# A change to a kernel

A Trainium2 kernel in raw Bass. Each change is traced through the code before it is run; then its result is given, and at the end why.

## The inputs

From the reference program:

~~~python
D_MODEL = 1024
BATCH = 1
SEQ = 256
DEPTH = 2
DEC_BATCH = 8
DEC_SEQ = 4
PAST_LEN = 2048
PAGE_SIZE = 128
RET_HEADS = 4
RET_DK = 64
RET_DV = 128
ML_HEADS = 4
ML_DH = 128
CONV_W = 4
RW_HEADS = 8
RW_DH = 64
RW_LORA_W = 64
RW_LORA_A = 64
RW_LORA_G = 128
RET_W = RET_HEADS * RET_DV
ML_W = ML_HEADS * ML_DH
RW_W = RW_HEADS * RW_DH
BRANCH_W = RET_W
N_BRANCH = 3
RW_COLS = 3 * RW_W + RW_LORA_W + RW_LORA_A + RW_LORA_G
IN_SPLITS = (RET_HEADS * RET_DK, RET_HEADS * RET_DK, RET_W, RET_W,
             ML_W, ML_W, ML_HEADS, ML_HEADS, ML_W,
             RW_COLS, N_BRANCH * D_MODEL)
RW_SPLITS = (RW_W, RW_W, RW_W, RW_LORA_W, RW_LORA_A, RW_LORA_G)
N_IN = sum(IN_SPLITS)
D_FF = 2816
N_EXPERTS = 8
TOP_K = 2
D_FF_EXPERT = 1408
N_DENSE = (DEPTH + 1) // 2
N_MOE = DEPTH // 2
CHUNK = 128
NORM_EPS = 1e-6
GN_EPS = 1e-5
RW_GN_EPS = 64e-5
ROPE_BASE = 10000.0
RW_DECAY_SCALE = 0.606531
kernel_name = 'hybrid_retention_mlstm_rwkv7_moe_step'
~~~

The reference program's inputs, by name, type and shape:

~~~text
x_prompt: float32 [1, 256, 1024]
x_sample: float32 [8, 4, 1024]
state_ret: float32 [2, 8, 4, 64, 128]
state_mlstm_C: float32 [2, 8, 4, 128, 128]
state_mlstm_n: float32 [2, 8, 4, 128]
state_mlstm_m: float32 [2, 8, 4]
state_mlstm_conv: float32 [2, 8, 3, 512]
state_rwkv: float32 [2, 8, 8, 64, 64]
state_rwkv_shift: float32 [2, 8, 1792]
norm_mix: float32 [2, 1024]
w_in: float32 [2, 1024, 7944]
ret_gn: float32 [2, 512]
ml_conv_w: float32 [2, 4, 512]
ml_conv_b: float32 [2, 512]
ml_wq: float32 [2, 4, 128, 128]
ml_wk: float32 [2, 4, 128, 128]
ml_bi: float32 [2, 4]
ml_bf: float32 [2, 4]
ml_gn: float32 [2, 512]
ml_skip: float32 [2, 512]
rw_mu: float32 [2, 1792]
rw_w0: float32 [2, 512]
rw_w2: float32 [2, 64, 512]
rw_a0: float32 [2, 512]
rw_a2: float32 [2, 64, 512]
rw_g2: float32 [2, 128, 512]
rw_kk: float32 [2, 512]
rw_ka: float32 [2, 512]
rw_rk: float32 [2, 512]
rw_gn_w: float32 [2, 512]
rw_gn_b: float32 [2, 512]
w_branch: float32 [2, 3, 512, 1024]
w_out: float32 [2, 1024, 1024]
norm_ffn: float32 [2, 1024]
ffn_w_gate: float32 [1, 1024, 2816]
ffn_w_up: float32 [1, 1024, 2816]
ffn_w_down: float32 [1, 2816, 1024]
moe_router: float32 [1, 1024, 8]
moe_w_gate: float32 [1, 8, 1024, 1408]
moe_w_up: float32 [1, 8, 1024, 1408]
moe_w_down: float32 [1, 8, 1408, 1024]
final_norm: float32 [1024]
~~~

## The kernel

This version passes the check below. Parts that the changes do not touch are left out, as marked.

~~~python
from contextlib import ExitStack
import concourse.bass as bass
import numpy as np
from concourse import mybir
F32 = mybir.dt.float32
ACT = mybir.ActivationFunctionType
ALU = mybir.AluOpType
AX_X = mybir.AxisListType.X
P = 128
DEPTH = 2
D = 1024
KT = D // P
TP, SB, ST = 256, 8, 4
# ... lines 14 to 17 left out
DK = 64
# ... lines 19 to 31 left out
NC = TP // CH + 1
NP4 = 4
NU = NC * NP4
PW = 2 * P + P + TS
RING = 4
# ... lines 37 to 40 left out
LEVELS = (2, 4, 8, 16, 32)
# ... lines 42 to 51 left out
for _n, _w in (("if", KT * 8), ("wq", 512), ("wk", 512), ("lora", 512), ("g2", 512), ("router", KT * NE)):
# ... lines 53 to 65 left out
def shape_constants():
# ... lines 67 to 105 left out
    put("joins", np.tile(np.concatenate([join(m) for m in LEVELS], 1), (2, 1)))
# ... lines 107 to 125 left out
PLAN_N = 2 * (NE + MAXEXTRA + 1) + 1
PC = {}
_at = 0
for _n, _w in (("tri", 128), ("iota", MAXB * MB), ("iotac", MAXB), ("first", PLAN_N), ("more", (MAXB - 1) * NE),
# ... lines 130 to 134 left out
def plan_constants():
# ... lines 136 to 143 left out
    first = np.zeros(PLAN_N)
    first[0:NE], first[-1] = np.arange(NE), NE
    put("first", first)
# ... lines 147 to 152 left out
def mixer_slabs():
    early = [("mx", 0), ("mx", 1), ("mv", 0), ("mv", 1), ("rq", 0), ("rk", 0), ("rv", 0), ("rv", 1), ("mo", 0),
             ("mo", 1), ("rg", 0), ("rg", 1)] + [("zrw", i) for i in range(7)]
    units = [("unit", (n, d)) for n in (1, 0, 2) for d in range(KT)]
    return early, units, [("out", j) for j in range(4)]
EARLY, UNITS, OUTS = mixer_slabs()
NSLAB = len(EARLY) + len(UNITS) + len(OUTS)
NEARLY_DONE = 2 * KT
class Signal:
    def __init__(self, sem, per_layer=1):
        self.sem, self.per = sem, per_layer
# ... lines 164 to 167 left out
        self.sem, self.whole, self.offset = whole.sem, whole, offset
    def __call__(self, layer, k=1):
        return self.whole(layer, self.offset + k)
class Turns:
# ... lines 172 to 178 left out
    def pass_over(self, n):
        for _ in range(n):
# ... lines 181 to 189 left out
    def after(self, passes, turns, padded=0):
        for k in range(turns):
            self.used[(self.turn + k) % RING] += passes
        self.turn += passes * (turns + padded)
GROUPS = ([("mx", j) for j in range(4)] + [("mi", 0), ("mf", 0)] + [("mv", j) for j in range(6)] +
          [("rq", j) for j in range(2)] + [("rk", j) for j in range(2)] + [("rv", j) for j in range(6)] +
# ... lines 196 to 209 stand in the diff
def piece_of(kind, j):
    if kind in ("mi", "mf"):
        return None, 0, False
# ... lines 213 to 215 left out
NPROJ = sum(not piece_of(*g)[2] for g in GROUPS)
def seq4(ap):
    return ap.rearrange("p (b t) -> p b t", t=ST)
def build(nc, a, o):
    with ExitStack() as ctx:
# ... lines 221 to 231 left out
        y_ret, y_ml = sb("y_ret", [P, 4, T]), sb("y_ml", [P, 4, T])
# ... lines 233 to 246 left out
        def at(start, *dims):
            n = int(np.prod(dims))
            assert start + n <= ARENA, (start, dims)
# ... lines 250 to 308 left out
        BK = at(17982, NP4, NC, 2 * CH)
        KR = at(20542, NP4, NC, 2 * CH)
        UV = at(23102, NC, 512)
        PL = at(25662, NP4, 4 + SB)
        rw_o = at(25710, 4, T)
        G = at(0, NC, 2, NP4 * P)
# ... lines 315 to 319 left out
        BKt = at(7680, NC, 512)
# ... lines 321 to 350 left out
        slot_fr = [sig(f"slab_used{s}") for s in range(RING)]
# ... lines 352 to 390 left out
        u_gate, u_sig, u_mul, u_add = sig("unit_gate", 24), sig("unit_sigmoid", 24), sig("unit_product", 24), sig("unit_sum", 24)
# ... lines 392 to 408 left out
        def _(sp):
            turns = Turns()
            def load(turns, src, width):
                s, n = turns.take()
                if not isinstance(n, int) or n > 0:
                    sp.wait_ge(slot_fr[s].sem, n)
# ... lines 415 to 462 left out
        def _(pe):
# ... lines 464 to 469 left out
            def norm(n):
# ... lines 471 to 476 left out
            def groups(l, first, end):
                for n in range(first, end):
# ... lines 479 to 481 left out
                    bank = ps[:, n % 4, :]
                    if kind in ("mi", "mf"):
# ... lines 484 to 486 left out
                        for k in range(KT):
                            last = mm(bank[0:NH, 0:T], lw[:, off + 8 * k:off + 8 * k + 4], xn[:, k, :],
# ... lines 489 to 491 left out
                    tokens = kind in ("mv", "rv")
                    piece, part, is_last = piece_of(kind, j)
                    if current[0] != (l, kind, piece):
                        current[0], current[1] = (l, kind, piece), slab(turns)
                    s = current[1]
                    for k in range(KT):
                        if tokens:
                            c0, m = TOK[part]
                            last = mm(bank[0:m, 0:256], xn[:, k, c0:c0 + m], ring[:, s, 256 * k:256 * k + 256],
                                      start=(k == 0), stop=(k == KT - 1))
                        else:
                            w0 = 256 * k + P * part
                            last = mm(bank[:, 0:T], ring[:, s, w0:w0 + P], xn[:, k, :],
                                      start=(k == 0), stop=(k == KT - 1))
                    if is_last:
                        last.then_inc(slot_fr[s].sem, 1)
# ... lines 508 to 539 left out
            def mlstm_head(l, h):
# ... lines 541 to 557 left out
                for bank, part in ((7, "num"), (4, "den")):
# ... lines 559 to 561 left out
                    mm(ps[:, bank, 0:TP], left(0), ml_PW[:, 0:TP], start=True, stop=False, skip_group_check=True)
                    mm(ps[:, bank, P:TP], left(1), ml_PW[:, TP:TP + P], start=False, stop=False,
                       skip_group_check=True)
                    last = mm(ps[:, bank, TP:T], left(2), ml_PW[0:TS, TP + P:PW], start=False, stop=False,
                              skip_group_check=True)
                    if part == "num":
                        for b in range(SB):
                            cs = slice(ST * b, ST * b + ST)
                            mm(ps[:, bank, TP + ST * b:TP + ST * b + ST], C0[:, b, h, :], qa[:, cs],
                               start=False, stop=(b == SB - 1), skip_group_check=True)
                    else:
                        mm(ps[:, bank, TP:T], C("ones", P), nq, start=False, stop=True,
# ... lines 574 to 608 left out
            def retention_scores(l, h):
# ... lines 610 to 614 left out
                bank, r = 4 + h % 2, slice(p0, p0 + DK)
                mm(ps[:, bank, 0:TP], qr[r, 2 + i, 0:P], qr[r, i, 0:TP], start=True, stop=True)
                mm(ps[:, bank, TP:TP + P], qr[r, 2 + i, P:TP], qr[r, i, P:TP], start=True, stop=True)
                mm(ps[0:TS, bank, TP + P:PW], qr[r, 2 + i, TP:T], qr[r, i, TP:T], start=True,
                   stop=True).then_inc(r_sc.sem, 1)
            def retention_values(l, h):
# ... lines 621 to 628 left out
                bank, w = 6 + h % 2, rpw[:, h % 2, :]
                mm(ps[:, bank, 0:TP], rvt[:, 0, P * h:P * h + P], w[:, 0:TP], start=True, stop=False,
                   skip_group_check=True)
                mm(ps[:, bank, P:TP], rvt[:, 1, P * h:P * h + P], w[:, TP:TP + P], start=False, stop=False,
                   skip_group_check=True)
                mm(ps[:, bank, TP:T], rvt[0:TS, 2, P * h:P * h + P], w[0:TS, TP + P:PW], start=False, stop=False,
                   skip_group_check=True)
                for b in range(SB):
                    last = mm(ps[:, bank, TP + ST * b:TP + ST * b + ST], S0_ret[r, b, i, :],
# ... lines 638 to 659 left out
            def rwkv_prepare(l):
                pe.wait_ge(*w_thl(l))
                pe.wait_ge(*hn_y(l, 2))
                for n in range(12):
                    which, j = n // 4, n % 4
                    if n >= 2:
                        pe.wait_ge(*w_lorae(l, n - 1))
                    r = (slice(0, DK), slice(DK, P), slice(0, P))[which]
# ... lines 668 to 683 stand in the diff
                        last = pe.transpose(ps[0:w, 2 + c % 2, P * j:P * j + P], zs[:, 8 + j, CH * c:CH * c + w],
                                            C("ident", P))
# ... lines 686 to 692 stand in the diff
                for c in range(NC):
                    for p in range(2):
                        n, r = 2 * c + p, slice(CH * p, CH * p + CH)
                        if n >= 4:
                            pe.wait_ge(*w_g1e(l, n - 3))
                        for j in range(NP4):
# ... lines 699 to 706 stand in the diff
                    if n >= 2:
                        pe.wait_ge(*w_g2e(l, n - 1))
                    for c in range(c0, min(c0 + 2, NC)):
                        for j in range(NP4):
                            at_ = 256 * (c - c0) + CH * j
# ... lines 712 to 717 stand in the diff
                pe.wait_ge(*w_g1e(l, 10))
                for m in range(len(LEVELS)):
                    for g in range(3):
# ... lines 721 to 728 left out
                    fill(l, 1)
                    for g in range(3):
                        us = range(8 * g, min(8 * g + 8, NU))
                        pe.wait_ge(*w_ye(l, 3 * m + g + 1))
                        for u in us:
# ... lines 734 to 750 stand in the diff
                        last = pe.transpose(ps[:, 2 + c, P * j:P * j + P], BK[:, j, c, :], C("ident", P))
                    last.then_inc(w_bt.sem, 1)
            def head_cols(h):
                return slice(CH * h, CH * h + CH)
            def rwkv_chunk(l, c):
                sample = c == NC - 1
# ... lines 757 to 760 left out
                if sample:
# ... lines 762 to 772 left out
                if not sample:
# ... lines 774 to 782 left out
                if sample:
# ... lines 784 to 786 left out
                    last.then_inc(w_ct.sem, 1)
                else:
                    for j in range(NP4):
# ... lines 790 to 802 stand in the diff
                        last = mm(ps[:, 4, P * j:P * j + P], BKt[:, c, P * j:P * j + P], UV[:, c, P * j:P * j + P],
                                  start=True, stop=True)
                    last.then_inc(w_s.sem, 1)
                for h in range(2 * NP4):
                    j, p = h // 2, h % 2
                    last = mm(ps[CH * p:CH * p + CH, obank, CH * j:CH * j + CH], UV[:, c, head_cols(h)],
# ... lines 809 to 814 stand in the diff
                    if b >= 2:
                        pe.wait_ge(*w_sta(l, b - 1))
                    for j in range(NP4):
# ... lines 818 to 856 stand in the diff
                base = 24 * l + NEARLY_DONE
                with pe.Fori(0, 2) as i:
                    inner = turns.loop(i, 4)
                    s = [0] * 4
                    for k in range(4):
                        s[k] = slab(inner)
                        pe.wait_ge(u_sig.sem, i * 4 + (base + k - 3))
                        unit_gate(l, s[k], k, 0, KT)
                    pe.wait_ge(*rw_y(l))
                    for k in range(4):
                        pe.wait_ge(u_mul.sem, i * 4 + (base + k - 1))
                        unit_branch(s[k], 4 + k % 2, y_rw)
                turns.after(2, 4)
                pe.wait_ge(*u_add(l, 24))
                for d in range(KT):
# ... lines 872 to 879 left out
                    last.then_inc((slot_fr[s] if d % 2 else f_out).sem, 1)
            def route():
# ... lines 882 to 902 left out
                for bank, src in ((6, ex), (7, posn)):
                    for i, (c0, m) in enumerate(TOK):
                        last = pe.transpose(ps[0:NE, bank, c0:c0 + m], src[0:m, i, :], C("ident", m, m))
# ... lines 906 to 933 left out
            def experts():
# ... lines 935 to 941 left out
                with pe.Fori(0, npass) as i:
# ... lines 943 to 945 left out
                    for f in range(FT):
# ... lines 947 to 950 left out
                        for w in range(2):
# ... lines 952 to 955 left out
                            last.then_inc((slot_fr[s] if w else g_done).sem, 1)
                    pe.wait_ge(sc_e.sem, i * KT + KT)
                    gather(i + 1)
                    for f in range(FT):
# ... lines 960 to 968 left out
                        if f % 2 == 1 or f == FT - 1:
                            last.then_inc(slot_fr[s].sem, 1)
# ... lines 971 to 973 left out
            def feed_forward():
                with pe.Fori(0, NDENSE) as e:
                    inner = turns.loop(e, FT + KT, 1)
                    for f in range(FT):
                        s = slab(inner)
                        pe.wait_ge(h_done.sem, e * FT + (f + (2 if f < 2 else 1)))
                        for w in range(2):
# ... lines 981 to 984 left out
                            last.then_inc((slot_fr[s] if w else g_done).sem, 1)
                    for d in range(KT):
# ... lines 987 to 993 left out
                        last.then_inc(slot_fr[s].sem, 1)
                turns.after(NDENSE, FT + KT, 1)
            pe.wait_ge(ld_con.sem, 64)
            for l in range(DEPTH):
                norm(2 * l)
# ... lines 999 to 1018 left out
                    retention_values(l, h)
                    groups(l, AT_RET + h, AT_RET + h + 1)
                retention_state(l)
# ... lines 1022 to 1028 stand in the diff
                rwkv_tokens(l)
                for c in range(NC):
                    rwkv_chunk(l, c)
                rwkv_sample_state(l)
# ... lines 1033 to 1036 left out
                norm(2 * l + 1)
# ... lines 1038 to 1042 left out
            norm(2 * DEPTH)
        @block.scalar
        def _(act):
# ... lines 1046 to 1052 left out
            def norm(n):
                if n == 0:
                    act.wait_ge(ld_x.sem, 16)
                elif n % 2 == 1:
                    act.wait_ge(*x_mix(n // 2, 8))
                    act.wait_ge(st_rw.sem, 32 * (n // 2 + 1))
                elif n == 2:
# ... lines 1060 to 1064 left out
            def projections(l, first, end):
                for n in range(first, end):
                    kind, j = GROUPS[n]
                    piece, part, is_last = piece_of(kind, j)
                    if piece is not None and current[0] != (l, kind, piece):
                        current[0] = (l, kind, piece)
                        current[1:] = turns.take()
                    if is_last:
                        act.wait_ge(slot_fr[current[1]].sem, current[2] + 1)
                    else:
                        act.wait_ge(*proj(l, sum(not piece_of(*g)[2] for g in GROUPS[:n + 1])))
# ... lines 1076 to 1080 left out
                    elif kind == "zrw":
# ... lines 1082 to 1084 left out
                    elif kind in ("mi", "mf"):
                        w = 0 if kind == "mi" else 1
                        last = A(rows[0:NH, w, :], src[0:NH, :], ACT.Identity, bias=gate_bias[:, l, w:w + 1])
                    elif kind in ("mv", "rv"):
                        m = TOK[part][1]
                        dst = (mvt if kind == "mv" else rvt)[0:m, part, 256 * piece:256 * piece + 256]
                        last = A(dst, ps[0:m, n % 4, 0:256], ACT.Copy)
                    elif kind in ("rq", "rk"):
                        last = A(rqk[:, j + (2 if kind == "rk" else 0), :], src, ACT.Copy,
                                 scale=1.0 if kind == "rq" else DK ** -0.5)
                    elif kind == "mo":
                        last = A(y_ml[:, j, :], src, ACT.Sigmoid)
                    else:
                        last = A(y_ret[:, j, :], src, ACT.Silu)
                    last.then_inc(evac.sem, 1)
            def head_norm(q, src, sq):
# ... lines 1101 to 1110 stand in the diff
                A(rows[0:NH, 2, :], rows[0:NH, 2, :], ACT.Ln, bias=1.0).then_inc(u_exp.sem, 1)
                projections(l, AT_GATES, AT_KEYS)
                act.wait_ge(*lf_ok(l))
                A(rows[0:NH, 3, :], rows[0:NH, 3, :], ACT.Exp)
# ... lines 1115 to 1147 left out
            def rwkv_prepare(l):
# ... lines 1149 to 1153 left out
                for n in range(12):
                    which, j = n // 4, n % 4
                    act.wait_ge(*w_lora(l, n + 1))
                    src = ps[:, 4 + n % 2, 0:T]
                    if which == 2:
                        last = A(rw_g[:, j, :], src, ACT.Copy)
                    else:
# ... lines 1161 to 1169 stand in the diff
                A(rw_e1, rw_e1, ACT.Exp).then_inc(w_E.sem, 1)
                for c in range(NC):
                    act.wait_ge(*w_vt(l, c + 1))
                    if c == 0:
# ... lines 1174 to 1181 stand in the diff
                        n = min(8, NU - 8 * g)
                        act.wait_ge(*w_y(l, 3 * m + g + 1))
                        A(Yc[:, 8 * g:8 * g + n, :], ps[:, 2 + g, 0:CH * n].rearrange("p (a b) -> p a b", a=n),
                          ACT.Copy).then_inc(w_ye.sem, 1)
                    if m < len(LEVELS) - 1:
                        for q in (0, 2, 4):
                            act.wait_ge(*w_t(l, 5 * m + q + 1))
# ... lines 1189 to 1202 stand in the diff
                        A(CX, ps[:, 7, 0:256].rearrange("p (j q n) -> p j q n", j=4, q=2), ACT.Copy)\
                            .then_inc(w_cxe.sem, 1)
                    act.wait_ge(*w_u(l, c + 1))
                    A(UV[0:CH, c, :], ps[0:CH, 3, :], ACT.Copy).then_inc(w_ue.sem, 1)
                    if c < NC - 1:
# ... lines 1208 to 1219 stand in the diff
                    A(gate[:, u % 2, :], ps[:, 0, 0:T], ACT.Sigmoid).then_inc(u_sig.sem, 1)
            def closing(l):
                base = 24 * l + NEARLY_DONE
# ... lines 1223 to 1259 left out
            for l in range(DEPTH):
                norm(2 * l)
# ... lines 1262 to 1272 left out
                projections(l, AT_STATE, AT_MLNORM)
                head_norm(3 * l, ml_o, ml_sq)
                projections(l, AT_MLNORM, AT_RET)
# ... lines 1276 to 1286 stand in the diff
                closing(l)
                norm(2 * l + 1)
                if l == 0:
# ... lines 1290 to 1292 left out
            norm(2 * DEPTH)
        @block.vector
        def _(dve):
# ... lines 1296 to 1305 left out
            def end(ap, n):
                return ap.unsqueeze(len(ap.shape)).broadcast_to(list(ap.shape) + [n])
            def norm(n):
# ... lines 1309 to 1317 left out
            def head_norm(q, src, sq, n, eps, finish):
# ... lines 1319 to 1321 left out
                for j in range(4):
                    dve.wait_ge(hn_v.sem, 4 * q + j + 1)
                    last = TSC(sq[:, j, :], ps[:, 4 + j, 0:T], 1.0 / n, eps, MUL, ADD)
# ... lines 1325 to 1331 stand in the diff
                dve.wait_ge(ld_hist.sem, 32 * (l + 1))
                dve.memset(mxp[:, :, 0:XPAD], 0.0)
                dve.memset(z[:, :, 0:1], 0.0)
# ... lines 1335 to 1365 left out
            def mlstm_gates(l):
# ... lines 1367 to 1378 left out
                m0b = end(m0[:, l, :], ST)
# ... lines 1380 to 1394 left out
            def mlstm_keys(l):
                dve.wait_ge(*mqk_e(l, 11))
                for i, (_, m) in enumerate(TOK):
                    v = mkt[0:m, i, :].rearrange("p (h e) -> p h e", h=NH)
                    last = TT(v, v, end(gwc[0:m, 8 * i + 4:8 * i + 8], P), MUL)
                last.then_inc(kdec_ok.sem, 1)
            def mlstm_head(l, h):
# ... lines 1402 to 1406 left out
                n0v = end(n0.rearrange("p (b h) -> p b h", b=SB)[:, :, h], ST)
# ... lines 1408 to 1434 left out
            def update(l, b):
                link(TT(C0[:, b, :, :], C0[:, b, :, :], end(aL[:, b, :], P), MUL))
# ... lines 1437 to 1439 left out
            def mlstm_finish(l):
# ... lines 1441 to 1447 left out
                TT(y_ml[:, :, :], ml_o, y_ml[:, :, :], MUL).then_inc(hn_y.sem, 1)
            def retention(l):
# ... lines 1450 to 1458 left out
                for i, (_, m) in enumerate(TOK):
# ... lines 1460 to 1462 left out
                    TT(dst, src, end(C("kdec", NH, m, NH * i), DK), MUL).then_inc(r_ktd.sem, 1)
# ... lines 1464 to 1484 left out
            def retention_finish(l):
# ... lines 1486 to 1489 left out
                TT(y_ret[:, :, :], ret_o, y_ret[:, :, :], MUL).then_inc(hn_y.sem, 1)
            def rwkv_prepare(l):
                dve.wait_ge(st_ml.sem, 64 * (l + 1))
                dve.wait_ge(*evac(l, NG))
                dve.tensor_copy(shift_out[:, :, 0:1], z[:, :, TP:TP + 1])
# ... lines 1495 to 1503 stand in the diff
                    TT(d, b[:, :, 0:ST], b[:, :, 1:], SUB)
                    last = STT(zs[:, j, 0:TP], zs[:, j, 0:TP], V(l, "mu", j), z[:, j, 1:1 + TP], MUL, ADD)
                link(last)
# ... lines 1507 to 1509 left out
                last.then_inc(w_zs.sem, 1)
                dve.wait_ge(*w_zs(l))
                for j in range(4):
# ... lines 1513 to 1519 stand in the diff
                link(last)
                link(STT(rw_kp, rw_e2, 1.0, zs[:, 4:8, :], ADD, MUL))
                for j in range(4):
# ... lines 1523 to 1529 left out
                unit_sums(l, "square")
                dve.wait_ge(*w_ssq(l))
                link(TT(rw_kk, rw_kk, rw_e1, MUL))
                dve.wait_ge(st_ret.sem, 32 * (l + 1))
# ... lines 1534 to 1539 stand in the diff
                link(last)
                TT(rw_e2, rw_e1, rw_lw, SUB).then_inc(w_F.sem, 1)
# ... lines 1542 to 1547 stand in the diff
                        out = dst[:, j, 0:NC - 1, CH * q:CH * q + CH]
                        TT(out, x[:, j, 0:TP].rearrange("p (c s) -> p c s", c=NC - 1),
                           y[:, j, 0:TP].rearrange("p (c s) -> p c s", c=NC - 1), MUL)
                    return TT(dst[:, :, NC - 1, CH * q:CH * q + TS], x[:, :, TP:T], y[:, :, TP:T], MUL)
                blocks(KR, 0, rw_kk, rw_e2)
                blocks(KR, 1, zs[:, 0:4, :], rw_e1)
                blocks(BK, 0, rw_a, rw_lw)
                blocks(BK, 1, rw_kp, rw_lw)
# ... lines 1556 to 1563 stand in the diff
                    for p in range(2):
                        n = 2 * c + p
                        dve.wait_ge(*w_g1(l, n + 1))
# ... lines 1567 to 1574 stand in the diff
                    r = slice(CH * p, CH * p + CH)
                    dve.wait_ge(*w_g2(l, n + 1))
                    for c in range(c0, min(c0 + 2, NC)):
                        src = ps[r, 6 + n % 2, 256 * (c - c0):256 * (c - c0) + 256].rearrange("p (j e) -> p j e", j=4)
                        mask = con[r, CON["a_p" if c < NC - 1 else "a_s"]:][:, 0:CH]
# ... lines 1580 to 1582 left out
                for p in range(2):
                    r = slice(CH * p, CH * p + CH)
                    m0_, m0t = con[0:CH, CON["join0"]:][:, 0:CH], con[r, CON["join0t"]:][:, 0:CH]
                    for c in range(NC):
                        TT(Xc[r, 4 * c:4 * c + 4, :],
# ... lines 1588 to 1598 stand in the diff
                        n = min(8, NU - 8 * g)
                        us = slice(8 * g, 8 * g + n)
                        dve.wait_ge(*w_p(l, 3 * m + g + 1))
# ... lines 1602 to 1604 left out
                    if m < len(LEVELS) - 1:
                        for q in (1, 3):
                            dve.wait_ge(*w_t(l, 5 * m + q + 1))
# ... lines 1608 to 1614 stand in the diff
                dve.wait_ge(*w_sz(l))
            def rwkv_chunks(l):
                for c in range(NC):
                    dve.wait_ge(*w_r(l, c + 1))
                    if c == NC - 1:
# ... lines 1620 to 1632 left out
                        last = TT(Sbd[r, :, dg], Sbd[r, :, dg], src, ADD)
                    link(last)
                    for p in range(2):
# ... lines 1636 to 1652 stand in the diff
                link(TT(S0bd[:, b, :, :], S0bd[:, b, :, :], src, ADD))
                TT(S0bd[:, b, :, :], S0bd[:, b, :, :], end(PL[:, :, 4 + b], P), MUL).then_inc(w_sta.sem, 1)
            def rwkv_finish(l):
                for j in range(4):
                    last = STT(rw_o[:, j, :], rw_o[:, j, :], V(l, "gn_w", j), rw_sq[:, j, :], MUL, MUL)
                link(last)
                for j in range(4):
                    last = STT(rw_o[:, j, :], rw_o[:, j, :], V(l, "gn_b", j), rw_bv[:, j, :], ADD, ADD)
# ... lines 1661 to 1670 stand in the diff
                    g, m = gate[:, u % 2, :], mixed[:, u % KT, :]
                    TT(m if u < KT else g, ps[:, 1, 0:T], g, MUL).then_inc(u_mul.sem, 1)
                    dve.wait_ge(*u_mul(l, u + 1))
                    if u < KT:
                        dve.sem_inc(u_add.sem, 1)
                    else:
                        TT(m, m, g, ADD).then_inc(u_add.sem, 1)
            def closing(l):
                base = 24 * l + NEARLY_DONE
                with dve.Fori(0, 2) as i:
                    inner = turns.loop(i, 4)
                    for k in range(4):
                        s, used = inner.take()
                        dve.wait_ge(u_sig.sem, i * 4 + (base + k + 1))
                        dve.wait_ge(slot_fr[s].sem, used + 1)
# ... lines 1686 to 1690 left out
                for d in range(KT):
# ... lines 1692 to 1694 left out
                    else:
                        dve.wait_ge(slot_fr[s].sem, used + 1)
                    TT(X[:, d, :], X[:, d, :], ps[:, 6 + d % 2, 0:T], ADD).then_inc(x_mix.sem, 1)
            def route():
# ... lines 1699 to 1718 left out
                link(TT(cum, cum, end(cnt, NE), ALU.is_le))
# ... lines 1720 to 1726 left out
                TT(ex, ex, end(cnt2, NE), MUL)
# ... lines 1728 to 1742 left out
                dve.tensor_copy(draft[0:1, :], PCON("first", PLAN_N, 1))
# ... lines 1744 to 1773 left out
            def experts():
# ... lines 1775 to 1782 left out
                with dve.Fori(0, npass) as i:
# ... lines 1784 to 1788 left out
                    for f in range(FT):
# ... lines 1790 to 1798 left out
                        dve.wait_ge(slot_fr[s].sem, used + 1)
# ... lines 1800 to 1803 left out
                    dve.wait_ge(slot_fr[s].sem, used + 1)
                    dve.tensor_copy(yg[:, 512:D], ps[:, 7, :]).then_inc(yg_d.sem, 1)
                scattered(npass)
            def feed_forward():
                with dve.Fori(0, NDENSE) as e:
                    inner = turns.loop(e, FT + KT, 1)
                    for f in range(FT):
                        s, used = inner.take()
                        dve.wait_ge(s_done.sem, e * FT + (f + 1))
                        dve.wait_ge(slot_fr[s].sem, used + 1)
                        TT(hid[:, f, :], ps[:, 2 * (f % 3) + 1, 0:T], sil[:, f % 3, :], MUL).then_inc(h_done.sem, 1)
                    for d in range(KT):
                        s, used = inner.take()
                        dve.wait_ge(slot_fr[s].sem, used + 1)
# ... lines 1818 to 1824 left out
            for l in range(DEPTH):
                turns.pass_over(len(EARLY))
                norm(2 * l)
# ... lines 1828 to 1845 left out
                norm(2 * l + 1)
# ... lines 1847 to 1851 left out
            norm(2 * DEPTH)
        @block.gpsimd
        def _(pool):
            for l in range(DEPTH):
# ... lines 1856 to 1882 left out
                pool.memset(UV[CH:P, NC - 1, :], 0.0).then_inc(w_zuv.sem, 1)
                for k, t in enumerate((BK, KR)):
                    pool.wait_ge(*w_zuv(l, 2 + k))
                    v = t[:, :, NC - 1, :].rearrange("p j (q s) -> p j q s", q=2)[:, :, :, TS:]
                    pool.memset(v, 0.0).then_inc(w_zuv.sem, 1)
                pool.wait_ge(*so_ok(l))
                pool.dma_start(o["shift"][l], shift_out[:, :, :]).then_inc(st_small.sem, 16)
# ... lines 1890 to 1901 left out
def kernel(**inputs):
# ... lines 1903 to 1924 left out
    first = {"rq": 0, "rk": 256, "rv": 512, "rg": 1024, "mx": 1536, "mv": 2048, "mo": 2568, "zrw": 3080}
# ... lines 1926 to 1928 left out
    for n, (kind, j) in enumerate(EARLY + UNITS + OUTS):
# ... lines 1930 to 1934 left out
        elif kind == "out":
            mix[:, n] = w_out[..., 256 * j:256 * j + 256].reshape(DEPTH, P, SLOT)
        else:
            c0 = first[kind] + 256 * j
# ... lines 1939 to 1941 left out
    cut = lambda w: w.reshape(-1, KT, P, FT, P).transpose(0, 3, 2, 1, 4).reshape(-1, P, KT * P)
# ... lines 1943 to 1965 left out
    shapes = {"y": (P, KT, T), "conv": (DEPTH, P, 4, 27), "shift": (DEPTH, P, ZT, 9), "m": (DEPTH, NH, 9),
# ... lines 1967 to 1983 left out
    shift = r["shift"].transpose(0, 3, 2, 1).reshape(DEPTH, 9, -1)
# ... lines 1985 to 1989 left out
    out = (y[:TP].reshape(1, TP, D), y[TP:].reshape(SB, ST, D), ret_p, C_p, n_p, m_p, conv_p, rw_p, shift[:, 0:1],
           ret_s, C_s, n_s, m_s, conv_s, rw_s, shift[:, 1:])
    return tuple(_np.ascontiguousarray(v) for v in out)
~~~

## The check

Each version is built for the chip and then run in the instruction-level simulator with its race detector on. The run must end, and the outputs must be finite and agree with the reference within bounds. A version can fail by a data race, a semaphore race, a deadlock, NaN or inf, wrong values, a read of memory that it has not written, or a refusal by the build. The simulator fills memory that was never written with NaN and refuses most reads of bytes that still belong to an earlier tile.

## Change 1, to the kernel above

~~~diff
--- before.py
+++ after.py
@@ -196,14 +196,16 @@
           [("mo", j) for j in range(4)] + [("rg", j) for j in range(4)] + [("zrw", j) for j in range(ZT)])
 NG = len(GROUPS)
 AT_CONV, AT_GATES, AT_KEYS, AT_HEADS, AT_STATE, AT_MLNORM, AT_ROTATE, AT_RET, AT_RSTATE = 12, 13, 15, 18, 30, 34, 36, 38, 42
-PLACES = [("norm0", 3), ("norm1", 3), ("shift0", 3), ("shift1", 3), ("square", 3), ("decay0", 3), ("decay1", 3),
-          ("gram0", 3), ("gram1", 3)] + [(f"invert{m}", 3) for m in range(len(LEVELS))] + [("chunks", 6)]
-assert sum(n for _, n in PLACES) == 3 * NEARLY_DONE
-def units_at(place):
+PLACES = [("norm", 24), ("shift", 24), ("lora", 10), ("square", 12), ("bonus", 24), ("pre", 12), ("gram", 6), ("first", 24)]
+PLACES += [(f"invert{m}", 6) for m in range(len(LEVELS) - 1)] + [("tokens", 2)]
+PLACES += [(f"chunk{c}", 4) for c in range(NC - 1)] + [("samples", 14)]
+PRODUCTS = KT + 4
+assert sum(n for _, n in PLACES) == PRODUCTS * NEARLY_DONE, sum(n for _, n in PLACES)
+def units_at(place, product):
     first = 0
     for name, n in PLACES:
         if name == place:
-            return range(first // 3, (first + n) // 3)
+            return [u for u in range(NEARLY_DONE) if first < PRODUCTS * u + product <= first + n]
         first += n
 def through(kind):
     return 1 + max(n for n, g in enumerate(GROUPS) if g[0] == kind)
@@ -668,16 +670,19 @@
                     off = LW["g2" if which == 2 else "lora"] + P * j
                     mm(ps[:, 4 + n % 2, 0:T], lw[r, off:off + P], (lora_g if which == 2 else lora_in)[r, :],
                        start=True, stop=True).then_inc(w_lora.sem, 1)
+                    if n >= 2:
+                        fill(l, 1)
                 pe.wait_ge(*w_lorae(l, 12))
                 pe.wait_ge(*w_sq(l))
                 for j in range(4):
                     mm(ps[:, 4 + j, 0:T], C("ones64", P), rw_e1[:, j, :], start=True, stop=True)\
                         .then_inc(w_ss.sem, 1)
-                fill(l)
+                fill(l, 12)
                 pe.wait_ge(*w_rk(l))
                 for j in range(4):
                     mm(ps[:, 4 + j, 0:T], C("ones64", P), rw_e2[:, j, :], start=True, stop=True)\
                         .then_inc(w_bo.sem, 1)
+                fill(l, 24)
                 for c in range(NC):
                     w = CH if c < NC - 1 else TS
                     for j in range(4):
@@ -686,7 +691,7 @@
                     last.then_inc(w_vt.sem, 1)
                     if 1 <= c < NC - 1:
                         pe.wait_ge(*w_vte(l, c))
-                fill(l, 6)
+                fill(l, 12)
                 pe.wait_ge(*w_vte(l, 5))
             def rwkv_gram(l):
                 pe.wait_ge(*w_pre(l))
@@ -699,8 +704,8 @@
                             last = mm(ps[:, 2 + n % 4, P * j:P * j + P], BK[r, j, c, :], KR[r, j, c, :],
                                       start=True, stop=True)
                         last.then_inc(w_g1.sem, 1)
-                        if n in (3, 7):
-                            fill(l)
+                        if n >= 4:
+                            fill(l, 1)
                 for n in range(6):
                     p, c0 = n % 2, 2 * (n // 2)
                     r = slice(CH * p, CH * p + CH)
@@ -712,6 +717,7 @@
                             last = mm(ps[r, 6 + n % 2, at_:at_ + CH], KR[r, j, c, 0:CH], BK[r, j, c, 0:CH],
                                       start=True, stop=True)
                     last.then_inc(w_g2.sem, 1)
+                fill(l, 24)
             def rwkv_invert(l):
                 pe.wait_ge(*w_x0(l))
                 pe.wait_ge(*w_g2e(l, 6))
@@ -734,17 +740,19 @@
                             last = mm(ps[:, 5 + g, CH * (u - 8 * g):CH * (u - 8 * g) + CH], Xbd[:, u, :],
                                       Yc[:, u, :], start=True, stop=True)
                         last.then_inc(w_p.sem, 1)
-                    fill(l, 1)
                     if m < len(LEVELS) - 1:
                         for q in range(5):
+                            if q == 4:
+                                fill(l, 3)
                             pe.wait_ge(*w_pe(l, 3 * m + q // 2 + 1))
                             for k in range(4):
                                 u = 4 * q + k
                                 last = pe.transpose(ps[0:CH, 2 + q, P * k:P * k + P], Xc[:, u, :],
                                                     C("ident", P))
                             last.then_inc(w_t.sem, 1)
-                    fill(l, 1)
+                        fill(l, 2)
             def rwkv_tokens(l):
+                fill(l, 1)
                 pe.wait_ge(*w_pe(l, 15))
                 for c in range(NC):
                     for j in range(NP4):
@@ -790,13 +798,14 @@
                         last = mm(ps[:, obank, CH * j:CH * j + CH], Sbd[:, j, :], KR[:, j, c, CH:2 * CH],
                                   start=(j == 0), stop=False, skip_group_check=True)
                     last.then_inc(w_oc.sem, 1)
-                fill(l, 1)
                 pe.wait_ge(*w_rn(l, c + 1))
                 for h in range(2 * NP4):
                     j, p = h // 2, h % 2
                     last = mm(ps[0:CH, 3, head_cols(h)], XT[0:CH, NP4 * c + j, CH * p:CH * p + CH],
                               Rn[0:CH, head_cols(h)], start=True, stop=True)
                 last.then_inc(w_u.sem, 1)
+                if not sample:
+                    fill(l, 1)
                 pe.wait_ge(*w_ue(l, c + 1))
                 if not sample:
                     for j in range(NP4):
@@ -809,6 +818,8 @@
                               G[:, c, p, P * j + CH:P * j + P], start=(sample and h < 2), stop=True,
                               skip_group_check=True)
                 last.then_inc(w_ob.sem, 1)
+                if not sample:
+                    fill(l, 3)
             def rwkv_sample_state(l):
                 for b in range(SB):
                     pe.wait_ge(*w_kb(l, b + 1))
@@ -818,39 +829,40 @@
                         last = mm(ps[:, 3 + b % 2, P * j:P * j + P], KBm[b % 2][:, P * j:P * j + P],
                                   UV[:, NC - 1, P * j:P * j + P], start=True, stop=True)
                     last.then_inc(w_st.sem, 1)
-                    if b == 1:
-                        fill(l, 1)
+                    if b < SB - 1:
+                        fill(l, 2)
             def unit_gate(l, s, bank, k0, k1):
                 for k in range(k0, k1):
                     last = mm(ps[:, bank, 0:T], ring[:, s, P * k:P * k + P], xn[:, k, :], start=(k == 0),
                               stop=(k == KT - 1))
                 if k1 == KT:
                     last.then_inc(u_gate.sem, 1)
-            def unit_branch(s, bank, y):
-                for k in range(4):
+            def unit_branch(s, bank, y, k0=0, k1=4):
+                for k in range(k0, k1):
                     last = mm(ps[:, bank, 0:T], ring[:, s, P * (KT + k):P * (KT + k) + P], y[:, k, :],
                               start=(k == 0), stop=(k == 3))
-                last.then_inc(slot_fr[s].sem, 1)
+                if k1 == 4:
+                    last.then_inc(slot_fr[s].sem, 1)
             filled = [0, 0]
-            def fill(l, pieces=3):
-                for _ in range(pieces):
-                    u, piece = filled[0] // 3, filled[0] % 3
-                    if piece == 0:
+            def fill(l, products):
+                for _ in range(products):
+                    u, k = filled[0] // PRODUCTS, filled[0] % PRODUCTS
+                    if k == 0:
                         filled[1] = slab(turns)
                         if u == 0:
                             pe.wait_ge(*evac(l, NG))
                         else:
                             pe.wait_ge(*u_sig(l, u))
-                        unit_gate(l, filled[1], 0, 0, 4)
-                    elif piece == 1:
-                        unit_gate(l, filled[1], 0, 4, KT)
-                    else:
+                    if k == KT:
                         if u % KT == 0:
                             pe.wait_ge(*hn_y(l, 1 + u // KT))
                         if u > 0:
                             pe.wait_ge(*u_add(l, u))
-                        unit_branch(filled[1], 1, (y_ml, y_ret)[u // KT])
-                    filled[0] = (filled[0] + 1) % (3 * NEARLY_DONE)
+                    if k < KT:
+                        unit_gate(l, filled[1], 0, k, k + 1)
+                    else:
+                        unit_branch(filled[1], 1, (y_ml, y_ret)[u // KT], k - KT, k - KT + 1)
+                    filled[0] = (filled[0] + 1) % (PRODUCTS * NEARLY_DONE)
             def closing(l):
                 pe.wait_ge(*u_sig(l, NEARLY_DONE))
                 pe.wait_ge(*u_add(l, NEARLY_DONE))
@@ -1022,7 +1034,7 @@
                 pe.wait_ge(*r_ssa(l, 8))
                 pe.wait_ge(*r_spe(l))
                 head_norm(3 * l + 1, ret_o, ret_sq, C("cent128", P), C("ones", P))
-                fill(l, 12)
+                fill(l, 48)
                 rwkv_prepare(l)
                 rwkv_gram(l)
                 rwkv_invert(l)
@@ -1101,10 +1113,11 @@
                 for j in range(4):
                     act.wait_ge(hn_x.sem, 4 * q + j + 1)
                     A(sq[:, j, :], src[:, j, :], ACT.Square).then_inc(hn_s.sem, 1)
-                if q % 3 == 1:
-                    unit_gates(q // 3, "norm0")
                 act.wait_ge(*hn_r(0, q + 1))
                 A(sq, sq, ACT.Sqrt).then_inc(hn_q.sem, 1)
+                if q % 3 == 1:
+                    unit_gates(q // 3, "norm")
+                    unit_gates(q // 3, "shift")
             def mlstm_gates(l):
                 act.wait_ge(*u_abs(l))
                 link(A(rows[0:NH, 2, :], rows[0:NH, 2, :], ACT.Exp, scale=-1.0))
@@ -1161,9 +1174,11 @@
                         last = A((rw_lw, rw_a)[which][:, j, :], src, ACT.Sigmoid,
                                  bias=V(l, ("w0", "a0")[which], j))
                     last.then_inc(w_lorae.sem, 1)
+                unit_gates(l, "lora")
                 unit_gates(l, "square")
                 act.wait_ge(*w_ssr(l))
                 A(rw_e1, rw_e1, ACT.Sqrt).then_inc(w_ssq.sem, 1)
+                unit_gates(l, "bonus")
                 act.wait_ge(*w_F(l))
                 A(rw_e2, rw_e2, ACT.Exp)
                 A(rw_lw, rw_e1, ACT.Exp, scale=-1.0)
@@ -1174,8 +1189,7 @@
                         act.wait_ge(*w_zuv(l, 4))
                     w = CH if c < NC - 1 else TS
                     A(UV[CH:CH + w, c, :], ps[0:w, 2 + c % 2, :], ACT.Copy).then_inc(w_vte.sem, 1)
-                for place in ("decay0", "decay1"):
-                    unit_gates(l, place)
+                unit_gates(l, "pre")
             def rwkv_invert(l):
                 for m in range(len(LEVELS)):
                     for g in range(3):
@@ -1189,14 +1203,14 @@
                             src = ps[0:CH, 2 + q, :].rearrange("p (a b) -> p a b", a=4)
                             A(Xbd[0:CH, 4 * q:4 * q + 4, 0:CH], src[:, :, 0:CH], ACT.Copy)
                             A(Xbd[CH:P, 4 * q:4 * q + 4, CH:P], src[:, :, CH:P], ACT.Copy).then_inc(w_te.sem, 1)
-                    unit_gates(l, f"invert{m}")
+                        unit_gates(l, f"invert{m}")
+                unit_gates(l, "tokens")
                 act.wait_ge(*w_pe(l, 15))
                 A(XT[0:CH, :, 0:CH], Xc[0:CH, :, :], ACT.Copy).then_inc(w_xt.sem, 1)
                 for c in range(NC):
                     act.wait_ge(*w_bt(l, c + 1))
                     A(BKt[:, c, :], ps[:, 2 + c, :], ACT.Copy).then_inc(w_bte.sem, 1)
             def rwkv_chunks(l):
-                chunk_units = [[u] for u in units_at("chunks")]
                 for c in range(NC):
                     if c == NC - 1:
                         act.wait_ge(*w_cx(l))
@@ -1208,12 +1222,10 @@
                         act.wait_ge(*w_ob(l, c + 1))
                         A(rw_o[:, :, CH * c:CH * c + CH],
                           ps[:, 5 + c % 2, 0:256].rearrange("p (a b) -> p a b", a=4), ACT.Copy).then_inc(w_oe.sem, 1)
-                    if c in (1, 4):
-                        unit_gates_of(l, chunk_units[c // 3])
+                        unit_gates(l, f"chunk{c}")
+                unit_gates(l, "samples")
             def unit_gates(l, place):
-                unit_gates_of(l, units_at(place))
-            def unit_gates_of(l, units):
-                for u in units:
+                for u in units_at(place, KT):
                     act.wait_ge(*u_gate(l, u + 1))
                     if u >= 2:
                         act.wait_ge(*u_add(l, u - 1))
@@ -1276,11 +1288,9 @@
                 retention(l)
                 projections(l, AT_RSTATE, NG)
                 head_norm(3 * l + 1, ret_o, ret_sq)
-                for place in ("norm1", "shift0", "shift1"):
-                    unit_gates(l, place)
                 rwkv_prepare(l)
-                for place in ("gram0", "gram1"):
-                    unit_gates(l, place)
+                unit_gates(l, "gram")
+                unit_gates(l, "first")
                 rwkv_invert(l)
                 rwkv_chunks(l)
                 head_norm(3 * l + 2, rw_o, rw_sq)
@@ -1325,7 +1335,7 @@
                 link(last)
                 dve.reciprocal(sq, sq).then_inc(hn_r.sem, 1)
                 if q % 3 == 1:
-                    unit_sums(q // 3, "norm0")
+                    unit_sums(q // 3, "norm", 0, 1)
                 dve.wait_ge(*hn_q(0, q + 1))
                 finish()
             def histories(l):
@@ -1495,9 +1505,9 @@
                 zq = z[:, :, 1 + TP:].rearrange("p j (b t) -> p j b t", b=SB)
                 link(dve.tensor_copy(shift_out[:, :, 1:], zq[:, :, :, ST]))
                 dve.sem_inc(so_ok.sem, 1)
-                unit_sums(l, "norm1")
+                unit_sums(l, "norm", 1)
                 link(TT(zs[:, :, 0:TP], z[:, :, 0:TP], z[:, :, 1:1 + TP], SUB))
-                unit_sums(l, "shift0")
+                unit_sums(l, "shift", 0, 1)
                 for j in range(ZT):
                     b = zq[:, j]
                     d = seq4(zs[:, j, TP:T])
@@ -1513,7 +1523,8 @@
                     last = TSC(rw_kk[:, j, :], zs[:, 4 + j, :], V(l, "kk", j), None, MUL)
                 link(last)
                 TT(rw_e1, rw_kk, rw_kk, MUL).then_inc(w_sq.sem, 1)
-                unit_sums(l, "shift1")
+                unit_sums(l, "shift", 1)
+                unit_sums(l, "lora")
                 dve.wait_ge(*w_lorae(l, 12))
                 for j in range(4):
                     last = TSC(rw_e2[:, j, :], rw_a[:, j, :], -1.0, V(l, "ka", j), ADD, MUL)
@@ -1534,6 +1545,7 @@
                 for j in range(4):
                     dve.wait_ge(*w_bo(l, j + 1))
                     TT(rw_bv[:, j, :], ps[:, 4 + j, 0:T], zs[:, 8 + j, :], MUL)
+                unit_sums(l, "bonus", 0, 1)
                 link(TSC(rw_lw, rw_lw, -RW_DECAY, None, MUL))
                 for j in range(4):
                     last = dve.tensor_tensor_scan(rw_e1[:, j, :], C("reset64", T), rw_lw[:, j, :], 0.0, MUL, ADD)
@@ -1542,6 +1554,7 @@
                 dve.wait_ge(*w_F(l))
                 dve.wait_ge(*w_zuv(l, 4))
                 link(TT(rw_a, rw_a, rw_kk, MUL))
+                unit_sums(l, "bonus", 1)
                 dve.wait_ge(*w_E(l))
                 def blocks(dst, q, x, y):
                     for j in range(NP4):
@@ -1556,8 +1569,7 @@
                 dve.tensor_copy(PL[:, :, 0:4], rw_e1[:, :, CH - 1:TP:CH])
                 link(dve.tensor_copy(PL[:, :, 4:], rw_e1[:, :, TP + ST - 1:T:ST]))
                 dve.sem_inc(w_pre.sem, 1)
-                unit_sums(l, "decay0")
-                unit_sums(l, "decay1")
+                unit_sums(l, "pre")
             def rwkv_gram(l):
                 for c in range(NC):
                     mask = C("gram_p" if c < NC - 1 else "gram_s", P)
@@ -1567,8 +1579,7 @@
                         TT(G[:, c, p, :].rearrange("p (j e) -> p j e", j=4),
                            ps[:, 2 + n % 4, :].rearrange("p (j e) -> p j e", j=4), mid(mask, 4), MUL)\
                             .then_inc(w_g1e.sem, 1)
-                        if n in (5, 9):
-                            unit_sums(l, f"gram{n // 6}")
+                unit_sums(l, "gram")
                 dve.wait_ge(*w_zab(l, 2))
                 for n in range(6):
                     p, c0 = n % 2, 2 * (n // 2)
@@ -1588,11 +1599,14 @@
                            G[0:CH, c, p, :].rearrange("p (j e) -> p j e", j=4)[:, :, 0:CH], mid(m0_, 4), MUL)
                     dg = slice(CH * p, CH * p + CH)
                     link(TT(Xbd[r, :, dg], Abd[r, :, dg], mid(m0t, NU), MUL))
+                    if p == 1:
+                        unit_sums(l, "first", 0, 1)
                     eye = con[r, CON["ident64"]:][:, 0:CH]
                     TT(Xc[r, :, :], Xc[r, :, :], mid(eye, NU), ADD)
                     last = TT(Xbd[r, :, dg], Xbd[r, :, dg], mid(eye, NU), ADD)
                 last.then_inc(w_x0.sem, 1)
                 dve.wait_ge(*w_x0(l))
+                unit_sums(l, "first", 1)
             def rwkv_invert(l):
                 for m in range(len(LEVELS)):
                     for g in range(3):
@@ -1608,7 +1622,8 @@
                             src = ps[0:CH, 2 + q, :].rearrange("p (a b) -> p a b", a=4)
                             dve.tensor_copy(Xbd[0:CH, 4 * q:4 * q + 4, 0:CH], src[:, :, 0:CH])
                             dve.tensor_copy(Xbd[CH:P, 4 * q:4 * q + 4, CH:P], src[:, :, CH:P]).then_inc(w_to.sem, 1)
-                    unit_sums(l, f"invert{m}")
+                        unit_sums(l, f"invert{m}")
+                unit_sums(l, "tokens")
                 dve.wait_ge(*w_pe(l, 15))
                 dve.tensor_copy(XT[0:CH, :, CH:P], Xc[CH:P, :, :]).then_inc(w_xt.sem, 1)
                 dve.memset(Sbd, 0.0).then_inc(w_sz.sem, 1)
@@ -1636,17 +1651,15 @@
                         r, dg = slice(CH * p, CH * p + CH), slice(CH * p, CH * p + CH)
                         last = TT(Sbd[r, :, dg], Sbd[r, :, dg], end(PL[r, :, c], CH), MUL)
                     last.then_inc(w_su.sem, 1)
-                    if c == 2:
-                        unit_sums_of(l, units_at("chunks")[0:1])
+                    unit_sums(l, f"chunk{c}")
                 for b in range(SB):
                     if b >= 2:
                         dve.wait_ge(*w_st(l, b - 1))
                     TSC(KBm[b % 2], BKt[:, NC - 1, :], C("bmask2", 1, P, b), None, MUL).then_inc(w_kb.sem, 1)
                     if b > 0:
                         rwkv_update(l, b - 1)
-                    if b == 2:
-                        unit_sums_of(l, units_at("chunks")[1:2])
                 rwkv_update(l, SB - 1)
+                unit_sums(l, "samples")
             def rwkv_update(l, b):
                 dve.wait_ge(*w_st(l, b + 1))
                 src = ps[:, 3 + b % 2, :].rearrange("p (j e) -> p j e", j=4)
@@ -1661,10 +1674,8 @@
                 last.then_inc(hn_y.sem, 1)
                 dve.wait_ge(*hn_y(l, 3))
                 TT(y_rw[:, :, :], rw_o, rw_g, MUL).then_inc(rw_y.sem, 1)
-            def unit_sums(l, place):
-                unit_sums_of(l, units_at(place))
-            def unit_sums_of(l, units):
-                for u in units:
+            def unit_sums(l, place, first=0, end=None):
+                for u in units_at(place, PRODUCTS)[first:end]:
                     s, used = turns.take()
                     dve.wait_ge(*u_sig(l, u + 1))
                     dve.wait_ge(slot_fr[s].sem, used + 1)
~~~

### Trace

1. Hunks in order.
 - PLACES is rebuilt in products. `units_at(place, product)` selects units by when product 8 (gate) or 12 (branch) falls.
 - PE: `fill` issues single products, banks 0 and 1, with waits on `u_sig`, `u_add`, `hn_y`. Its calls move in prepare, gram, invert, tokens, chunks and sample state. `unit_branch` takes k0/k1.
 - ACT: `unit_gates` calls move (reads bank 0, increments `u_sig`).
 - DVE: `unit_sums` calls move (reads bank 1, increments `u_add`) and take a slice `first:end`.

2. Does the assertion hold? NEARLY_DONE = 16 and PRODUCTS = 12, so 192 is wanted. With five chunks (four `chunk{c}` places): 24+24+10+12+24+12+6+24 = 136, plus 4·6 = 160, plus 2 = 162, plus 4·4 = 178, plus 14 = 192. It holds.

3. Do the PE calls match? Norm and shift: `fill(l, 48)`. Lora: n = 2..11 gives 10. Then 12, 24, 12. Gram: n = 4..9 gives 6. Then 24. Invert: the kept `fill(l, 1)` plus 3 plus 2 is 6 for m < 4. Tokens: m = 4 gives 1, plus 1 in `rwkv_tokens`. Chunks: 1+3 for c = 0..3. Samples: b = 0..6 times 2 is 14. All agree.

4. Which units fall where?
 - Place ends: norm 24, shift 48, lora 58, square 70, bonus 94, pre 106, gram 112, first 136, invert0..3 142/148/154/160, tokens 162, chunk0..3 166/170/174/178, samples 192.
 - Gates, at 12u+8: norm u0,u1; shift u2,u3; lora u4; square u5; bonus u6,u7; pre u8; first u9,u10; invert0 u11; invert2 u12; chunk0 u13; chunk3 u14; samples u15.
 - Sums, at 12u+12: norm u0,u1; shift u2,u3; square u4; bonus u5,u6; pre u7; gram u8; first u9,u10; invert1 u11; invert3 u12; chunk1 u13; samples u14 (180) and u15 (192).

5. First trips. Unit 0 starts after `evac(l, NG)`. Does ACT block before giving `hn_q`? Its gates now come after `A(sq, sq, ACT.Sqrt).then_inc(hn_q.sem, 1)`, so no. DVE's u0 sum waits `u_sig` 1, which ACT gives next. Unit 2's branch needs `u_add(l, 2)`, which is DVE's `unit_sums(l, "norm", 1)` in prepare; DVE's head norm no longer waits on PE there. Unit 3's branch needs u2's sum, "shift" 0:1. These close.

6. Lora. Products 48 to 57 are u4's k = 0..9. At k = 8 `fill` waits `u_add(l, 4)`, u3's sum; `unit_sums(l, "shift", 1)` stands before `dve.wait_ge(*w_lorae(l, 12))`, so DVE gets there. ACT takes u4 only after all twelve evacuations, so `w_lorae` is not held back.

7. Square to pre. Product 68 waits u4's sum, in "square" before DVE's wait on `w_ssq`; ACT reaches u5 from gate product 67, ahead of that. Product 80 waits u5's sum, after the `w_bo` products, issued before `fill(l, 24)`. Product 92 waits u6's sum, which stands before `dve.wait_ge(*w_E(l))` but after `w_F` and `w_zuv`. ACT reaches `w_F` after u7's gate, product 91, so PE's stop at 92 does not hold it. The pool lines behind the first `w_zuv` are left out. Product 104 waits u7's sum, after `w_pre`; DVE needs only ACT's `w_E` there.

8. Gram and first. Product 116 waits u8's sum, placed after ten `w_g1e`; PE has issued all of gram by then. Product 128 waits u9's sum, inside DVE's p == 1 pass after the six `w_g2e`. It closes. Inside `unit_sums` the parameter `end` hides the helper `end(...)`, but the printed body uses it only as a slice bound.

9. Invert. Product 140 (u11, k = 8) waits u10's sum, given after `w_x0`. Product 144 waits `u_sig` 12, ACT's invert0. Product 152 waits u11's sum in invert1; 156 waits u12's sigmoid in invert2. Each is one level earlier, so none waits on the future.

10. Chunks. c = 0 issues 162 to 165; 164 waits u12's sum from invert3. c = 1 finishes u13 at 167 and starts u14 at 168 on `u_sig` 14, from chunk0. DVE's chunk1 sum follows `w_su` and needs 167, which PE issues after `w_ob`. c = 3 issues 174 to 177: 176 is u14's k = 8 and waits `u_add(l, 14)`, u13's sum of chunk1. ACT's chunk3 gives u14's sigmoid. These proceed.

11. Samples on PE, two products after each `w_st` increment. b = 0: 178, 179, finishing u14. b = 1: 180, 181, opening u15 on `u_sig` 15. b = 2, 3, 4: 182 to 187, the rest of u15's gate. b = 5: 188, which is u = 15, k = 8. There `if u > 0: pe.wait_ge(*u_add(l, u))` asks for fifteen sums, so unit 14's sum must be done.

12. Who gives the fifteenth sum, and when? By step 4 it is in "samples", and DVE calls `unit_sums(l, "samples")` only after `rwkv_update(l, SB - 1)`. The DVE loop at b = 7 calls `rwkv_update(l, 6)`, which begins `dve.wait_ge(*w_st(l, b + 1))`, that is `w_st` 7. PE increments `w_st` 7 only on its trip b = 6. PE stands in the fill of trip b = 5, with `w_st` at 6.

13. Can anything break that ring? DVE at b = 6 passes `w_st(l, 5)`, issues KBm and `rwkv_update(l, 5)` on `w_st` 6, which is there. At b = 7 it passes `w_st(l, 6)`, then stops on 7. Only `unit_sums` adds to `u_add` before closing, and `u_add` then stands at 14 for the layer. PE waits for DVE's sum, DVE waits for PE's next state product: a cycle in layer 0, with no timing in it. The removed `units_at("chunks")[1:2]` call at b == 2 used to place the last sum inside that loop.

14. Banks 0 and 1 remain guarded: gate u follows `u_sig(l, u)` and branch u follows `u_add(l, u)`. No race is visible before the stop.

15. Forecast: the run reaches the sample states of the first layer and halts there, PE on `u_add` 15 and DVE on `w_st` 7. This is certain on every schedule and no earlier fault shows in the printed lines.

Verdict before the run: it deadlocks (chance of passing: 3 in 100).

### Result

The version deadlocked.

~~~text
DeadlockException: Deadlock detected!
simulate(): machine quiescent with 23 timeline(s) still parked — deadlock:
  core 0 I-2495: parked on SemWait { wait: SyncWait { sync_type: semaphore, id: 228, ant_name: Some("unit_sum"), wait_mode: sem_ge_imm, wait_value: Some(15), wait_reg: None }, receive_overhead_ns: 29 }
  core 0 I-6111: parked on SemWait { wait: SyncWait { sync_type: semaphore, id: 159, ant_name: Some("hn_x"), wait_mode: sem_ge_imm, wait_value: Some(9), wait_reg: None }, receive_overhead_ns: 8 }
  core 0 I-7559: parked on SemWait { wait: SyncWait { sync_type: semaphore, id: 223, ant_name: Some("w_st"), wait_mode: sem_ge_imm, wait_value: Some(7), wait_reg: None }, receive_overhead_ns: 7 }
[cut]
~~~

## Trying a fix

Steps 11 to 13 found it. I-2495 is PE on `unit_sum` 15, at product 188; I-7559 is DVE on `w_st` 7. The repair moves only unit 14's sum into the state loop, where its removed call stood. The message is cut after three of 23 timelines.

~~~diff
--- before.py
+++ after.py
@@ -1659,6 +1659,8 @@
                     if b > 0:
                         rwkv_update(l, b - 1)
+                    if b == 2:
+                        unit_sums(l, "samples", 0, 1)
                 rwkv_update(l, SB - 1)
-                unit_sums(l, "samples")
+                unit_sums(l, "samples", 1)
             def rwkv_update(l, b):
                 dve.wait_ge(*w_st(l, b + 1))
~~~

Unit 14 has its sigmoid from `chunk3` and its last product, 179, from PE's trip b = 0, so DVE at b = 2 waits on nothing later than `w_st` 2. Its sum then releases product 188 at b = 5. The slice keeps unit 15 last, so counts and ring turns stay in order. The stopped run never reached the closing or layer 1, where a second fault could still hide; their counts are unchanged, so that risk looks small. Chance of passing: 90 in 100.

The patched version passed the check.

The pass confirms that placing unit 14's sum at b == 2 frees both parked waits, and that the closing and layer 1 hide no second fault the check can see. The patched version was not run on a chip. The patch cures the fault: it moves one sum and adds no wait. One statement made before that run is wrong: the removed call at b == 2, `units_at("chunks")[1:2]`, gave unit 15's sum. Unit 14's call was `units_at("chunks")[0:1]`, at c == 2 in the chunk loop, so the patch puts unit 14's sum at a later place than it had before the change. PE's fills, two per trip, stay as the change set them, and unit 15's sum stays after the loop. No other printed place needs mending.

## Why change 1 failed

The deciding rule is in the code: branch product k = 0 of unit u waits for u sums, so DVE has to issue the u-th sum before it waits for a state product that PE issues later.

Before the change the sample loop held one `fill`, at b == 1. It was unit 15's branch, and the fifteenth sum had already been issued in the chunk loop at c == 2. No later trip of the loop waited for a sum.

A chip would hang too (not run): the waits are in the program, and the Trainium skill's page on debugging hangs lists unsatisfiable semaphore waits as a cause.

The trace in hindsight. Steps 11 to 13 decided it, and they hold. The 192 total and the unit list of step 4 recount correctly.

Step 5 is false in "DVE's head norm no longer waits on PE there": `unit_sums(q // 3, "norm", 0, 1)` still waits inside head norm on `slot_fr[s].sem`, which PE increments after product 11. Its conclusion stands, since PE issues product 11 without any unit sum.

Step 7 left the pool lines behind `w_zuv` open. The first result settles that the run got past them in the first layer, and the pass of the patched version settles the whole program.

To carry over. When filler work moves into a loop whose trips another engine paces, number the filler products per trip, and check that every sum a product waits for is issued by the other engine before that engine waits for a later trip.
